# A change to a kernel

A Trainium2 kernel in Tile. Each change is traced through the code before it is run; then its result is given, and at the end why.

## The reference

~~~python
import math
import jax, jax.numpy as jnp
from jax import lax
import numpy as np
D_MODEL = 1024
BATCH = 1
SEQ = 1024
DEPTH = 1
CHUNK = 64
LEFT_CHUNKS = 8
BAND = (LEFT_CHUNKS + 1) * CHUNK
Q_BLOCK = 128
EPS = 1e-6
NEG = -1e30
A_HEADS = 8
A_HEAD_DIM = 64
A_WIDTH = A_HEADS * A_HEAD_DIM
REL_CLIP = 128
B_HEADS = 4
B_HEAD_DIM = 64
B_V_DIM = 2 * B_HEAD_DIM
B_QK_WIDTH = B_HEADS * 2 * B_HEAD_DIM
B_WIDTH = B_HEADS * B_V_DIM
T5_BUCKETS = 32
T5_MAX_DIST = 128
N_BRANCH = 2
D_FF = 2816
MIX_IN = 3 * A_WIDTH + 2 * B_QK_WIDTH + B_WIDTH + N_BRANCH * D_MODEL
SPLITS = list(np.cumsum([A_WIDTH, A_WIDTH, A_WIDTH, B_QK_WIDTH, B_QK_WIDTH, B_WIDTH]).tolist())
kernel_name = "hybrid_chunk_band_diff_attn_gated_macaron"
def rms_norm(x, g):
    xf = x.astype(jnp.float32)
    y = xf * lax.rsqrt(jnp.mean(xf * xf, axis=-1, keepdims=True) + EPS)
    return (y * g.astype(jnp.float32)).astype(x.dtype)
def swiglu_ffn(x, w_in, w_out):
    gate, up = jnp.split(x @ w_in, 2, axis=-1)
    return (jax.nn.silu(gate) * up) @ w_out
def t5_bucket(rel):
    nb = T5_BUCKETS // 2
    ret = jnp.where(rel > 0, nb, 0)
    n = jnp.abs(rel)
    max_exact = nb // 2
    nf = jnp.maximum(n, 1).astype(jnp.float32)
    large = max_exact + (jnp.log(nf / max_exact) / math.log(T5_MAX_DIST / max_exact)
                         * (nb - max_exact)).astype(jnp.int32)
    large = jnp.minimum(large, nb - 1)
    return ret + jnp.where(n < max_exact, n, large)
def chunked_band_attention(q, k, v, rel_table):
    b, s, h, d = q.shape
    nc = s // CHUNK
    qc = q.reshape(b, nc, CHUNK, h, d)
    pad = ((0, 0), (LEFT_CHUNKS * CHUNK, 0), (0, 0), (0, 0))
    kp = jnp.pad(k, pad).reshape(b, nc + LEFT_CHUNKS, CHUNK, h, d)
    vp = jnp.pad(v, pad).reshape(b, nc + LEFT_CHUNKS, CHUNK, h, d)
    kb = jnp.concatenate([kp[:, i:i + nc] for i in range(LEFT_CHUNKS + 1)], axis=2)
    vb = jnp.concatenate([vp[:, i:i + nc] for i in range(LEFT_CHUNKS + 1)], axis=2)
    sc = jnp.einsum('bcqhd,bckhd->bhcqk', qc, kb).astype(jnp.float32) * (d ** -0.5)
    qi = jnp.arange(CHUNK)[:, None]
    kj = jnp.arange(BAND)[None, :]
    rel = kj - LEFT_CHUNKS * CHUNK - qi
    bias = rel_table[:, jnp.clip(rel, -REL_CLIP, REL_CLIP) + REL_CLIP]
    sc = sc + bias[:, None].astype(jnp.float32)
    key_pos = (jnp.arange(nc)[:, None] - LEFT_CHUNKS) * CHUNK + jnp.arange(BAND)[None, :]
    sc = jnp.where((key_pos >= 0)[None, None, :, None, :], sc, NEG)
    p = jax.nn.softmax(sc, axis=-1).astype(v.dtype)
    o = jnp.einsum('bhcqk,bckhd->bcqhd', p, vb)
    return o.reshape(b, s, h * d)
def diff_attention(q, k, v, t5_table, lam, lambda_init, subln_g):
    b, s, h, _, d = q.shape
    nqb = s // Q_BLOCK
    qblocks = q.reshape(b, nqb, Q_BLOCK, h, 2, d).transpose(1, 0, 2, 3, 4, 5)
    key_pos = jnp.arange(s)
    key_chunk = key_pos // CHUNK
    scale = d ** -0.5
    def block(args):
        qblk, bi = args
        q_pos = bi * Q_BLOCK + jnp.arange(Q_BLOCK)
        sc = jnp.einsum('bqhrd,bkhrd->bhrqk', qblk, k).astype(jnp.float32) * scale
        bias = t5_table[:, t5_bucket(key_pos[None, :] - q_pos[:, None])]
        sc = sc + bias[None, :, None].astype(jnp.float32)
        allowed = key_chunk[None, :] <= (q_pos // CHUNK)[:, None]
        sc = jnp.where(allowed, sc, NEG)
        p = jax.nn.softmax(sc, axis=-1)
        attn = p[:, :, 0] - lam * p[:, :, 1]
        return jnp.einsum('bhqk,bkhe->bqhe', attn.astype(v.dtype), v)
    o = lax.map(block, (qblocks, jnp.arange(nqb)))
    o = o.transpose(1, 0, 2, 3, 4).reshape(b, s, h, 2 * d)
    o = rms_norm(o, subln_g) * (1.0 - lambda_init)
    return o.reshape(b, s, h * 2 * d)
def setup_inputs(seed: int = 0) -> dict:
    key = jax.random.key(seed)
    ks = jax.random.split(key, 24)
    def dense(k, shape, fan_in):
        return jax.random.normal(k, shape, jnp.float32) * (fan_in ** -0.5)
    def gain(k, shape):
        return 1.0 + 0.05 * jax.random.normal(k, shape, jnp.float32)
    L = DEPTH
    return {
        "x": jax.random.normal(ks[0], (BATCH, SEQ, D_MODEL), jnp.float32),
        "ffn1_norm": gain(ks[1], (L, D_MODEL)),
        "ffn1_w_in": dense(ks[2], (L, D_MODEL, 2 * D_FF), D_MODEL),
        "ffn1_w_out": dense(ks[3], (L, D_FF, D_MODEL), D_FF),
        "mix_norm": gain(ks[4], (L, D_MODEL)),
        "w_mix_in": dense(ks[5], (L, D_MODEL, MIX_IN), D_MODEL),
        "b_gate": 0.02 * jax.random.normal(ks[6], (L, N_BRANCH * D_MODEL), jnp.float32),
        "rel_bias_a": 0.1 * jax.random.normal(ks[7], (L, A_HEADS, 2 * REL_CLIP + 1), jnp.float32),
        "lambda_q1": 0.1 * jax.random.normal(ks[8], (L, B_HEAD_DIM), jnp.float32),
        "lambda_k1": 0.1 * jax.random.normal(ks[9], (L, B_HEAD_DIM), jnp.float32),
        "lambda_q2": 0.1 * jax.random.normal(ks[10], (L, B_HEAD_DIM), jnp.float32),
        "lambda_k2": 0.1 * jax.random.normal(ks[11], (L, B_HEAD_DIM), jnp.float32),
        "subln_g": gain(ks[12], (L, B_V_DIM)),
        "t5_bias": 0.1 * jax.random.normal(ks[13], (B_HEADS, T5_BUCKETS), jnp.float32),
        "w_branch_a": dense(ks[14], (L, A_WIDTH, D_MODEL), A_WIDTH),
        "w_branch_b": dense(ks[15], (L, B_WIDTH, D_MODEL), B_WIDTH),
        "w_o": dense(ks[16], (L, D_MODEL, D_MODEL), D_MODEL),
        "ffn2_norm": gain(ks[17], (L, D_MODEL)),
        "ffn2_w_in": dense(ks[18], (L, D_MODEL, 2 * D_FF), D_MODEL),
        "ffn2_w_out": dense(ks[19], (L, D_FF, D_MODEL), D_FF),
        "final_norm": gain(ks[20], (D_MODEL,)),
    }
def reference(x, ffn1_norm, ffn1_w_in, ffn1_w_out, mix_norm, w_mix_in, b_gate, rel_bias_a,
              lambda_q1, lambda_k1, lambda_q2, lambda_k2, subln_g, t5_bias,
              w_branch_a, w_branch_b, w_o, ffn2_norm, ffn2_w_in, ffn2_w_out, final_norm):
    b, s, _ = x.shape
    for li in range(DEPTH):
        x = x + 0.5 * swiglu_ffn(rms_norm(x, ffn1_norm[li]), ffn1_w_in[li], ffn1_w_out[li])
        u = rms_norm(x, mix_norm[li])
        proj = u @ w_mix_in[li]
        q_a, k_a, v_a, q_b, k_b, v_b, gate_logits = jnp.split(proj, SPLITS, axis=-1)
        y_a = chunked_band_attention(q_a.reshape(b, s, A_HEADS, A_HEAD_DIM),
                                     k_a.reshape(b, s, A_HEADS, A_HEAD_DIM),
                                     v_a.reshape(b, s, A_HEADS, A_HEAD_DIM),
                                     rel_bias_a[li])
        lambda_init = 0.8 - 0.6 * math.exp(-0.3 * li)
        lam = (jnp.exp(jnp.sum(lambda_q1[li].astype(jnp.float32) * lambda_k1[li].astype(jnp.float32)))
               - jnp.exp(jnp.sum(lambda_q2[li].astype(jnp.float32) * lambda_k2[li].astype(jnp.float32)))
               + lambda_init)
        y_b = diff_attention(q_b.reshape(b, s, B_HEADS, 2, B_HEAD_DIM),
                             k_b.reshape(b, s, B_HEADS, 2, B_HEAD_DIM),
                             v_b.reshape(b, s, B_HEADS, B_V_DIM),
                             t5_bias, lam, lambda_init, subln_g[li])
        g_a, g_b = jnp.split(jax.nn.sigmoid(gate_logits + b_gate[li]), 2, axis=-1)
        merged = g_a * (y_a @ w_branch_a[li]) + g_b * (y_b @ w_branch_b[li])
        x = x + merged @ w_o[li]
        x = x + 0.5 * swiglu_ffn(rms_norm(x, ffn2_norm[li]), ffn2_w_in[li], ffn2_w_out[li])
    return rms_norm(x, final_norm)
_drawn_inputs = setup_inputs
def setup_inputs(seed=0):
    import zlib
    import numpy as np
    out = dict(_drawn_inputs(seed))
    spreads = {}
    factors = {'b_gate': 8.0,
     'rel_bias_a': 8.0,
     'lambda_k1': 8.0,
     'lambda_q2': 8.0,
     'subln_g': 3.158,
     't5_bias': 2.675,
     'ffn2_norm': 3.146}
    for name, (base, spread) in spreads.items():
        noise = np.random.default_rng([zlib.crc32(name.encode()), seed]).standard_normal(out[name].shape)
        drawn = base * np.exp(spread * noise) if base else spread * noise
        out[name] = __import__('jax').numpy.asarray(drawn.astype(out[name].dtype))
    for name, factor in factors.items():
        out[name] = (out[name] * factor).astype(out[name].dtype)
    return out
~~~

## The kernel

This version passes the check below. Parts that the changes do not touch are left out, as marked.

~~~python
import math
from contextlib import ExitStack
import concourse.bass as bass
import concourse.tile as tile
from concourse import mybir
from concourse.masks import make_identity
from concourse._compat import with_exitstack
F32 = mybir.dt.float32
F32R = mybir.dt.float32r
AF = mybir.ActivationFunctionType
ALU = mybir.AluOpType
PSUM = bass.MemoryType.PSUM
DRAM = bass.MemoryType.DRAM
P = 128
S = 1024
D = 1024
NT = S // P
KT = D // P
HALF = 512
FF = 2816
NF = FF // P
NK = NF // 2
A_HEADS, A_DIM = 8, 64
B_HEADS, B_DIM = 4, 64
REL_CLIP = 128
EPS = 1e-6
BIG = 1e30
LAMBDA_INIT = 0.8 - 0.6 * math.exp(0.0)
QA, KA, VA, QB, KB, VB, GATE = 0, 512, 1024, 1536, 2048, 2560, 3072
# ... lines 30 to 37 left out
RAW, WU, TF, TT = 10, 10, 10, 3
WA = 640
EA = 768
WB = 1024
MIX = [n * 12 // 32 for n in range(32)] + [16]
HEADS = 5
SKEW = 32
EB = 1152
@with_exitstack
def hybrid_layer_kernel(ctx, tc, x, ffn1_norm, ffn1_w_in, ffn1_w_out, mix_norm, w_mix_in,
# ... lines 48 to 53 left out
    const = ctx.enter_context(tc.tile_pool(name="const", bufs=1))
    small = ctx.enter_context(tc.tile_pool(name="small", bufs=4))
    sb = ctx.enter_context(tc.tile_pool(name="sb", bufs=1))
    dram = ctx.enter_context(tc.tile_pool(name="dram", bufs=1, space=DRAM))
    def big(shape, name, dtype=F32R):
        return sb.tile(shape, dtype, tag="big", bufs=14, name=name)
    def raw_tile(shape, name="raw", dtype=F32):
        return sb.tile(shape, dtype, tag="raw", bufs=RAW, name=name)
    def unit(shape, name="unit"):
        return sb.tile(shape, F32R, tag="w", bufs=WU, name=name)
    def temp(shape, name="temp"):
        return sb.tile(shape, F32, tag="f", bufs=TF, name=name)
    def wtemp(shape, name, dtype=F32):
        return sb.tile(shape, dtype, tag="t", bufs=TT, name=name)
    def branch_unit(shape, name):
        return wtemp(shape, name, F32R)
    ident = const.tile([P, P], F32, name="ident")
    make_identity(nc, ident)
    junk = const.tile([P, D], mybir.dt.bfloat16, name="junk")
    neg_half = const.tile([P, 1], F32, name="neg_half")
    nc.vector.memset(neg_half, -0.5)
    def split(src, hi, lo, scale=None, on_pool=False):
        if scale is None:
            nc.scalar.copy(out=hi, in_=src)
        else:
            nc.scalar.activation(out=hi, in_=src, func=AF.Copy, scale=scale)
        h = hi.bitcast(F32)
        if scale is None:
            (nc.gpsimd if on_pool else nc.vector).tensor_tensor(out=lo, in0=src, in1=h, op=ALU.subtract)
        else:
            nc.vector.scalar_tensor_tensor(out=lo, in0=src, scalar=scale, in1=h,
                                           op0=ALU.mult, op1=ALU.subtract)
    def split_units(src, make=unit, on_pool=False):
        hi, lo = (make(list(src.shape), n) for n in ("whi", "wlo"))
        split(src, hi, lo, on_pool=on_pool)
        return hi, lo
    def add(out_, a, b, op=ALU.add):
        nc.vector.tensor_tensor(out=out_, in0=a, in1=b, op=op)
    def w_cols(w, c0, n, k0=0, nk=KT):
        return w.rearrange("(k p) f -> p k f", p=P)[:, k0:k0 + nk, c0:c0 + n]
    def load(src, tile_):
        nc.sync.dma_start(out=tile_, in_=src)
        return tile_
    def move(eng, dst, src):
        eng.dma_start(out=dst.bitcast(F32), in_=src.bitcast(F32))
    def mm3(ps, a, b, first, last, shared=False):
        nc.tensor.matmul(ps, a[0], b[0], start=first, stop=False, skip_group_check=shared)
        nc.tensor.matmul(ps, a[0], b[1], start=False, stop=False, skip_group_check=shared)
        nc.tensor.matmul(ps, a[1], b[0], start=False, stop=last, skip_group_check=shared)
    def load_gain(g, eng=nc.gpsimd):
        t = sb.tile([P, D], F32, tag="gain", bufs=1, name="gain")
        eng.dma_start(out=t, in_=g.partition_broadcast(P))
        return t
    def rsqrt(v, tag="r", bufs=4):
        r = small.tile([P, 1], F32, tag=tag, bufs=bufs, name="r")
        nc.gpsimd.tensor_tensor(out=r, in0=v, in1=neg_half, op=ALU.pow)
        return r
    def halves(xt):
        return [xt[:, :HALF], xt[:, HALF:]]
    def store_rows(dst, xt):
        for d in range(2):
            nc.sync.dma_start(out=dst[:, d * HALF:(d + 1) * HALF], in_=xt[d])
    PRODUCTS = (("A11", "B11", "q"), ("S1", "T1", "r"), ("A12", "B21", "s"), ("S2", "T2", "q"),
                ("S4", "B22", "r"), ("S3", "T3", "q"), ("A22", "N4", "q"))
    U_OPS = ("A11", "A12", "S1", "S2", "S3", "S4", "A22")
    def new_u(names):
        return {n: tuple(big([P, 4, HALF], f"{n}{c}") for c in "hl") for n in names}
    class Row:
        def __init__(self, x):
            self.x, self.ssq = x, small.tile([P, 2], F32, tag="rsq", bufs=10, name="rsq")
        def take(self, d=None):
            c = slice(0, D) if d is None else slice(d * HALF, (d + 1) * HALF)
            nc.scalar.activation(out=junk[:, :c.stop - c.start], in_=self.x[:, c], func=AF.Square, scale=D ** -0.5,
                                 accum_out=self.ssq[:, d or 0:(d or 0) + 1])
        def scale(self, gain):
            v = small.tile([P, 1], F32, tag="v", name="v")
            nc.vector.tensor_scalar(out=v, in0=self.ssq[:, 0:1], scalar1=EPS, scalar2=None, op0=ALU.add)
            nc.vector.scalar_tensor_tensor(out=self.x, in0=self.x, scalar=rsqrt(v), in1=gain,
                                           op0=ALU.mult, op1=ALU.mult)
        def take_right(self, gain):
            self.take(1)
            r = self.x[:, HALF:]
            add(r, r, gain[:, HALF:], ALU.mult)
        def scale_halves(self, gain):
            v = small.tile([P, 1], F32, tag="v", name="v")
            nc.vector.scalar_tensor_tensor(out=v, in0=self.ssq[:, 0:1], scalar=EPS, in1=self.ssq[:, 1:2],
                                           op0=ALU.add, op1=ALU.add)
            r = rsqrt(v)
            left, right = halves(self.x)
            nc.scalar.activation(out=right, in_=right, func=AF.Copy, scale=r)
            nc.vector.scalar_tensor_tensor(out=left, in0=left, scalar=r, in1=gain[:, :HALF],
                                           op0=ALU.mult, op1=ALU.mult)
    def put(u, name, t, rows, ps):
        tr = ps.tile([P, 4, P], F32, tag="tr", bufs=2, name="tr")
        for k in range(4):
            nc.tensor.transpose(tr[:, k, :], rows[:, k * P:(k + 1) * P], ident)
        split(tr, *(v[:, :, t * P:(t + 1) * P] for v in u[name]))
    def norm0(t, row0, u, ps):
        for d, name in enumerate(("A11", "A12")):
            put(u, name, t, halves(row0.x)[d], ps)
    def norm1a(t, row0, row1, u, ps):
        (a11, a12), (a21, a22) = halves(row0.x), halves(row1.x)
        s1 = temp([P, HALF], "s1")
        add(s1, a21, a22)
        add(a21, a11, a21, ALU.subtract)
        put(u, "S1", t, s1, ps)
        add(a11, s1, a11, ALU.subtract)
        add(a12, a12, a11, ALU.subtract)
        put(u, "S2", t, a11, ps)
        put(u, "S4", t, a12, ps)
    def norm1b(t, row1, u, ps):
        put(u, "S3", t, halves(row1.x)[0], ps)
        put(u, "A22", t, halves(row1.x)[1], ps)
    def weight_ops(blocks, shape):
        t = {}
        def diff(name, a, b):
            t[name] = wtemp(shape, name)
            add(t[name], a, b, ALU.subtract)
            return t[name]
        def get(name):
            if name == "T1":
                diff("T1", blocks["B12"], blocks["B11"])
            elif name == "T2":
                diff("T2", blocks["B22"], t["T1"])
            elif name == "T3":
                diff("T3", blocks["B22"], blocks["B12"])
            elif name == "N4":
                diff("N4", blocks["B21"], t["T2"])
            return split_units(t[name] if name in t else blocks[name])
        return get
    class Combine:
        def __init__(self, ps, shape, sink):
            self.ps, self.shape, self.sink, self.held, self.chains = ps, shape, sink, {}, {}
            self.spill = False
        def acc(self, m):
            name = "p" if self.spill and m == 0 else PRODUCTS[m][2]
            first = name not in self.chains
            if first:
                n = math.prod(self.shape[1:])
                full = self.ps.tile([P, HALF], F32, tag="mm", bufs=6, name="prod")[:, :n]
                self.chains[name] = (full if len(self.shape) == 2 else
                                     full.rearrange("p (a b) -> p a b", a=self.shape[1]))
            return self.chains[name], first
        def after(self, m, p):
            def hold(name):
                self.held[name] = temp(self.shape, name)
                nc.scalar.copy(out=self.held[name], in_=p)
            def give(name, th, blk):
                h = self.held[name]
                add(h, p, h)
                self.sink(th, blk, h)
            if self.spill and m == 0:
                hold("p1")
            elif self.spill and m < 4:
                name, args = (None, ("c22",), ("c11", 0, 0), ("c12",))[m][0], ((0, 0) if m == 2 else None)
                self.held[name] = temp(self.shape, name)
                add(self.held[name], p, self.held["p1"])
# ... lines 211 to 214 left out
            elif m in (0, 1, 3):
                hold(("c11", "c22", None, "c12")[m])
            elif m == 2:
                give("c11", 0, 0)
# ... lines 219 to 223 left out
    def flush():
        while later:
            later.pop()()
    class Pair:
        def __init__(self, w, c1, c2, u, ps, sink, spill=False):
            self.w, self.c, self.u = w, (c1, c2), u
            self.sums = Combine(ps, [P, HALF], sink)
            self.todo = list(range(len(PRODUCTS)))
            self.spill = spill
            self.sums.spill = spill
        def product(self, m, get):
            an, bn, _ = PRODUCTS[m]
            w = get(bn)
            acc, first = self.sums.acc(m)
            for k in range(4):
                mm3(acc, [v[:, k, :] for v in w], [v[:, k, :] for v in self.u[an]],
                    first and k == 0, k == 3, not first)
            self.sums.after(m, acc)
        def load(self, n):
            return load(w_cols(self.w, self.c[n], P), raw_tile([P, KT, P]))
        def head(self):
            r1 = self.load(0)
            get = weight_ops({"B11": r1[:, :4], "B21": r1[:, 4:]}, [P, 4, P])
            for m in (0, 2):
                self.product(m, get)
                self.todo.remove(m)
        def rest(self):
            r1, r2 = (self.load(n) for n in range(2))
            get = weight_ops({"B11": r1[:, :4], "B21": r1[:, 4:], "B12": r2[:, :4], "B22": r2[:, 4:]},
                             [P, 4, P])
            for n, m in enumerate(self.todo[:-1]):
                self.product(m, get)
                if n == 0:
                    flush()
            later.append(lambda: self.product(self.todo[-1], get))
    def run_all(gen):
        for _ in gen:
            pass
    def ffn_in(w_in, u, ps, extra=None):
        silu, hid = [], {}
        def put(name, i, src):
            nc.sync.dma_start(out=h_ops[name][i], in_=src)
# ... lines 266 to 301 left out
        for p in pairs[:HEADS]:
            p.head()
            yield
        for j, p in enumerate(pairs):
            if j < HEADS:
                keeps[j][0, 0] = load(begun[j], temp([P, HALF], "gb"))
            if extra and j in (5, 8, 11, 14):
                with tc.issue_after(silu[-1].ins):
                    next(extra, None)
            p.rest()
    OUT = {"P1": ("A11", "B11", "q", 0, 0), "P2": ("A12", "B21", "s", 0, 0), "P3": ("S4", "B22", "r", 0, 1),
           "P4": ("A22", "N4", "q", 1, 0), "P5": ("S1", "T1", "r", 1, 1), "P6": ("S2", "T2", "q", 0, 1),
           "P7": ("S3", "T3", "q", 1, 1)}
    FFN_ORDER = ("P1", "P5", "P6", "P3", "P7", "P2", "P4")
    WO_ORDER = ("P1", "P2", "P6", "P5", "P3", "P7", "P4")
    FFN_LOADS = {(0, 0): (("B11", 0, 8),), (0, 1): (("B11", 8, 11), ("B12", 0, 4)),
# ... lines 318 to 320 left out
    WO_LOADS = {(0, 0): (("B11", 0, 4), ("B21", 0, 4), ("B12", 0, 4), ("B22", 0, 4))}
    def out_projection(w_out, operand, order, loads, scale, x_src, x_dst, ps,
# ... lines 323 to 326 left out
        steps = []
        rows, whole = [[[None, None] for _ in range(4)] for _ in range(2)], [None] * 4
        def load_block(name, i0, i1):
            n = 2 if name == "B11" else 4
            for j0 in range(i0, i1, n):
                r = min(n, i1 - j0)
                b = raw_tile([P, 2, HALF], name) if n == 2 else big([P, 4, HALF], name, F32)
                nc.sync.dma_start(out=b[:, :r], in_=wv[int(name[1]) - 1][
                    :, j0:j0 + r, (int(name[2]) - 1) * HALF:int(name[2]) * HALF])
                for i in range(r):
                    blocks[name, j0 + i] = b[:, i, :]
# ... lines 338 to 350 left out
        def prepare(th, dh):
            for t in range(4):
                if th:
                    whole[t] = whole[t] or raw_tile([P, D], "xc")
                    rows[1][t] = halves(whole[t])
                elif t % 2 == 0 and rows[0][t][1 - dh] is None:
                    xu = big([P, 2, 2, HALF], "x", F32)
                    for n in range(4):
                        rows[0][t + n // 2][n % 2] = xu[:, n // 2, n % 2, :]
                load(x_src[4 * th + t][:, dh * HALF:(dh + 1) * HALF], rows[th][t][dh])
        for m, name in enumerate(order):
# ... lines 362 to 364 left out
            if first:
                banks[chain] = [ps.tile([P, HALF], F32, tag=tag, bufs=n, name="po") for tag, n in
# ... lines 367 to 400 left out
    def drams(n, shape, name, dtype=F32):
        return [dram.tile(shape, dtype, name=f"{name}{i}") for i in range(n)]
    def stored(name, i, c=slice(0, HALF)):
        if name != "A11":
            return load(h_ops[name][i][:, c], temp([P, c.stop - c.start], "ha"))
        if i % 4 == 0:
            stored.tile = big([P, 4, HALF], "ha", F32)
        return load(h_ops[name][i], stored.tile[:, i % 4, :])
    def renorm(x_dst, gain, u, ps, projection, extra_heads=0):
        row0, row1 = [], []
        def early():
            u.update(new_u(("A11", "A12")))
            for t in range(4):
                row0.append(Row(load(x_dst[t], raw_tile([P, D], "xt"))))
            for t in range(4):
                row0[t].take()
                row0[t].scale(gain)
                norm0(t, row0[t], u, ps)
        def mid(rows):
            for t in range(4):
                row1.append(Row(rows[t]))
                nc.sync.dma_start(out=x_dst[4 + t][:, HALF:], in_=rows[t][:, HALF:])
                row1[t].take_right(gain)
        def late(rows):
            u.update(new_u(("S1", "S2", "S4")))
            for t in range(4):
# ... lines 427 to 429 left out
                for _ in range(1 + extra_heads * (t == 0)):
                    next(projection, None)
                norm1a(t, row0[t], row1[t], u, ps)
            next(projection, None)
            u.update(new_u(("S3", "A22")))
            for t in range(4):
# ... lines 436 to 447 left out
    diag_a = dram.tile([A_HEADS, SKEW, EA], F32, name="diag_a")
    diag_b = dram.tile([B_HEADS, SKEW, EB], F32, name="diag_b")
    rows = lambda a: [a[t * P:(t + 1) * P, :] for t in range(NT)]
    gsub = const.tile([P, 1], F32, name="gsub")
    bg = const.tile([P, 16], F32, name="bg")
    neg_lam = const.tile([P, 1], F32, name="neg_lam")
    lams = []
    def setup(ps):
        def stage(shape, name):
            return sb.tile(shape, F32, tag="gain", bufs=1, name=name)
        def negate(dst, src):
            nc.gpsimd.tensor_scalar(out=dst, in0=src, scalar1=-1.0, scalar2=None, op0=ALU.mult)
        for q, k in ((lambda_q1, lambda_k1), (lambda_q2, lambda_k2)):
            qk = []
            for v in (q, k):
                vt = small.tile([P, B_DIM], F32, tag="lv", bufs=2, name="lv")
                nc.gpsimd.dma_start(out=vt, in_=v[0].partition_broadcast(P))
                qk.append(vt)
            dot = small.tile([P, 1], F32, tag="dot", name="dot")
            nc.vector.tensor_tensor_reduce(out=qk[0], in0=qk[0], in1=qk[1], scale=1.0, scalar=0.0,
                                           op0=ALU.mult, op1=ALU.add, accum_out=dot)
            lams.append(dot)
        nc.gpsimd.dma_start(out=gsub, in_=subln_g[0].rearrange("(p o) -> p o", o=1))
        nc.gpsimd.tensor_scalar(out=gsub, in0=gsub, scalar1=1.0 - LAMBDA_INIT, scalar2=None, op0=ALU.mult)
        bg_rows = stage([16, P], "bg_rows")
        nc.gpsimd.dma_start(out=bg_rows, in_=b_gate[0].rearrange("(j p) -> j p", p=P))
        trb = ps.tile([P, 4, P], F32, tag="tr", bufs=2, name="trb")
        nc.tensor.transpose(trb[:, 0, :16], bg_rows, ident[:16, :16])
        nc.vector.tensor_copy(out=bg, in_=trb[:, 0, :16])
        def spread(src, heads, n):
            return bass.AP(src.tensor, src.offset, [[n, heads], [0, P // heads], [1, n]])
        def write_rows(diag, heads, length, src, e0, e1):
            r = P // heads
            for c in range(SKEW // r):
                nc.gpsimd.dma_start(out=diag[:, c * r:(c + 1) * r, e0:e1], in_=src)
        yield
        ea = stage([P, EA], "ea")
        n_clip = EA - (2 * REL_CLIP + 1)
        nc.gpsimd.dma_start(out=ea[:, n_clip:], in_=spread(rel_bias_a[0], A_HEADS, 2 * REL_CLIP + 1))
        negate(ea[:, n_clip:], ea[:, n_clip:])
        nc.gpsimd.tensor_copy(out=ea[:, :n_clip], in_=ea[:, n_clip:n_clip + 1].to_broadcast([P, n_clip]))
        write_rows(diag_a, A_HEADS, EA, ea, 0, EA)
        yield
        tb = small.tile([P, 32], F32, tag="tb", bufs=1, name="tb")
        nc.gpsimd.dma_start(out=tb, in_=spread(t5_bias, B_HEADS, 32))
        for e0, e1 in ((0, EB - HALF), (EB - HALF, EB)):
            eb = stage([P, EB - HALF], "eb")
            for lo, hi, b in T5_RUNS:
                i0, i1 = max(lo + 1023, e0), min(hi + 1024, e1)
                if i0 < i1:
                    negate(eb[:, i0 - e0:i1 - e0], tb[:, b:b + 1].to_broadcast([P, i1 - i0]))
            write_rows(diag_b, B_HEADS, EB, eb[:, :e1 - e0], e0, e1)
            yield
    with tc.tile_pool(name="ps1", bufs=1, space=PSUM) as ps:
        u = new_u(U_OPS)
        gain = load_gain(ffn1_norm[0], nc.scalar)
        ffn1 = ffn_in(ffn1_w_in[0], u, ps, setup(ps))
        row0, row1 = [], []
        for t in range(4):
            row0.append(Row(load(rows(x)[t], raw_tile([P, D], "xt"))))
            row0[t].take()
            row0[t].scale(gain)
            norm0(t, row0[t], u, ps)
        for t in range(4):
            next(ffn1, None)
            row1.append(Row(load(rows(x)[4 + t], raw_tile([P, D], "xt"))))
            row1[t].take()
            row1[t].scale(gain)
            norm1a(t, row0[t], row1[t], u, ps)
        next(ffn1, None)
        for t in range(4):
            norm1b(t, row1[t], u, ps)
        run_all(ffn1)
        u2 = {}
        def project_v(br, c0):
            rw = [load(w_cols(w_mix, c0, HALF, 2 * r, 2), raw_tile([P, 2, HALF])) for r in range(4)]
            gets = [weight_ops({"B11": rw[q][:, :, :256], "B12": rw[q][:, :, 256:],
                                "B21": rw[2 + q][:, :, :256], "B22": rw[2 + q][:, :, 256:]},
                               [P, 2, 256]) for q in range(2)]
            def make_sink(a):
                def sink(th, blk, ap):
                    for s in range(2):
                        o = sb.tile([P, HALF], F32R, tag="f", bufs=TF, name="vo")
                        if br == 0:
                            hi = bass.AP(o.tensor, o.offset, [o.ap[0], [256, 2], [192, 2], [1, 64]])
                            lo = bass.AP(o.tensor, o[:, 64:65].offset, [o.ap[0], [256, 2], [64, 2], [1, 64]])
                            src = ap[:, s, :].rearrange("p (a b d) -> p a b d", a=2, b=2)
                        else:
                            hi, lo = (o.rearrange("p (h c d) -> p h c d", h=2, c=2)[:, :, c, :] for c in range(2))
                            src = ap[:, s, :].rearrange("p (h d) -> p h d", h=2)
                        split(src, hi, lo)
                        t = 4 * th + 2 * a + s
                        move(nc.sync, v_d[br][t * P:(t + 1) * P, blk * HALF:(blk + 1) * HALF], o)
                return sink
            ch = [Combine(ps, [P, 2, 256], make_sink(a)) for a in range(2)]
            for ms in ((0, 1), (2, 3), (4, 5), (6,)):
                ops = {}
                for a in range(2):
                    for m in ms:
                        an, bn, _ = PRODUCTS[m]
                        if a == 0:
                            ops[m] = [g(bn) for g in gets]
                        acc, first = ch[a].acc(m)
                        for s in range(2):
                            c = slice((2 * a + s) * P, (2 * a + s + 1) * P)
                            for k in range(4):
                                mm3(acc[:, s, :], [v[:, k, c] for v in u2[an]],
                                    [v[:, k % 2, :] for v in ops[m][k // 2]],
                                    first and s == 0 and k == 0, k == 3, not (first and s == 0))
                        ch[a].after(m, acc)
        def qk_sink(n):
            def sink(th, blk, ap):
                hi = sb.tile([P, HALF], F32R, tag="f", bufs=TF, name="qkh")
                own = (th, blk) != (1, 0)
                lo = ap if own else temp([P, HALF], "qkl")
                split(ap, hi, lo, scale=-0.125 if blk == 0 else None)
                lo = lo.bitcast(F32R)
                for c, v in enumerate((hi, lo)):
                    move(nc.sync, (k_d if blk else q_d)[n][c, :, th * HALF:(th + 1) * HALF], v)
            return sink
        def gate_sink(j):
            def sink(th, blk, ap):
                dst = ap if (th, blk) != (1, 0) else temp([P, HALF], "sig")
                nc.scalar.activation(out=dst, in_=ap, func=AF.Sigmoid, bias=bg[:, KT * blk + j:KT * blk + j + 1])
                nc.sync.dma_start(out=g_d[KT * blk + j][:, th * HALF:(th + 1) * HALF], in_=dst)
            return sink
        def mixer_in():
            pairs = []
            for n in range(8):
                q0, k0 = (QA, KA) if n < 4 else (QB, KB)
                pairs.append(Pair(w_mix, q0 + (n % 4) * P, k0 + (n % 4) * P, u2, ps, qk_sink(n)))
            pairs += [Pair(w_mix, GATE + j * P, GATE + D + j * P, u2, ps, gate_sink(j), j < 2) for j in range(KT)]
            for p in pairs[8:15]:
                p.head()
                yield
            for n, p in enumerate(pairs[10:15] + pairs[8:10] + pairs[:8] + pairs[15:]):
                p.rest()
                if n in (10, 11):
                    flush()
                    project_v(n - 10, (VA, VB)[n - 10])
        gain = load_gain(mix_norm[0])
        mix = mixer_in()
        out_projection(ffn1_w_out[0], stored, FFN_ORDER, FFN_LOADS, 0.5, rows(x), x_mid, ps,
                       *renorm(x_mid, gain, u2, ps, mix, 2))
        run_all(mix)
        flush()
    ys, last_y = [], []
    with tc.tile_pool(name="ps2", bufs=1, space=PSUM) as ps:
        e1, e2 = (small.tile([P, 1], F32, tag="le", bufs=2, name="le") for _ in range(2))
        nc.scalar.activation(out=e1, in_=lams[0], func=AF.Exp)
        nc.scalar.activation(out=e2, in_=lams[1], func=AF.Exp)
        nc.vector.tensor_tensor(out=e2, in0=e2, in1=e1, op=ALU.subtract)
        nc.vector.tensor_scalar(out=neg_lam, in0=e2, scalar1=-LAMBDA_INIT, scalar2=None, op0=ALU.add)
        def load_qkv(n):
            qs, ks, kl = (big([P, 2, S], name) for name in ("qs", "ks", "kl"))
            for c in range(2):
                half = slice(64 * c, 64 * c + 64)
                move(nc.sync, qs[half], q_d[n][c].rearrange("(h p) s -> p h s", p=64))
                for v, kt in enumerate((ks, kl)):
                    move(nc.sync, kt[half], k_d[n][v].rearrange("(h p) s -> p h s", p=64))
            vt = big([P, NT, 256], "vt")
            move(nc.sync, vt, v_d[n // 4].rearrange("(t p) c -> p t c", p=P)[:, :, (n % 4) * 256:(n % 4 + 1) * 256])
            return qs, ks, kl, vt
        def scores(qkv, h, i, k0, w):
            qs, ks, kl, _ = qkv
            n = 1 if w <= HALF else 2
            wc = w // n
            sc = ps.tile([P, 2, HALF], F32, tag="sc", bufs=2, name="sc")
            c = slice(i * P, (i + 1) * P)
            for m in range(n):
                kc = slice(k0 + m * wc, k0 + (m + 1) * wc)
                nc.tensor.matmul(sc[:, m, :wc], qs[:, h, c], ks[:, h, kc], start=True, stop=False)
                nc.tensor.matmul(sc[:, m, :wc], qs[:, h, c], kl[:, h, kc], start=False, stop=True)
            return sc[:, :n, :wc], n
        def softmax(sc, n, nb, dst, rs):
            mn = small.tile([P, 1], F32, tag="mn", name="mn")
            d3 = dst.rearrange("p (n w) -> p n w", n=n)
            nc.vector.tensor_tensor_reduce(out=d3, in0=sc, in1=nb.rearrange("p (n w) -> p n w", n=n),
                                           scale=1.0, scalar=3e38, op0=ALU.add, op1=ALU.min, accum_out=mn)
            nc.scalar.activation(out=dst, in_=dst, func=AF.Exp, bias=mn, scale=-1.0, accum_out=rs)
        def transpose_p(blocks):
            pt = ps.tile([P, 4, P], F32, tag="pt", bufs=2, name="pt")
            for b, p in enumerate(blocks):
                nc.tensor.transpose(pt[:, b, :], p, ident)
            return split_units(pt[:, :len(blocks), :].rearrange("p b q -> p (b q)"))
        def bias_rows(dst, diag, h, length, w):
            nc.gpsimd.memset(dst[:64, w - 64:], BIG)
            if diag is diag_a:
                nc.gpsimd.memset(dst[64:, :64], BIG)
            for p in range(0, P, SKEW):
                c0, c1 = (0, w - 64) if p < 64 else (64 if diag is diag_a else 0, w)
                nc.sync.dma_start(out=dst[p:p + SKEW, c0:c1],
                                  in_=bass.AP(diag.tensor, diag.offset + h * SKEW * length + P - 1 - p + c0,
                                              [[length - 1, SKEW], [1, c1 - c0]]))
        def run(jobs):
            live = []
            for job in list(jobs) + [None] * 4:
                if callable(job):
                    job()
                    continue
                for g in [job] + live[::-1] if job else live[::-1]:
                    next(g, None)
                live = (live + [job] if job else live)[-4:]
        def jobs_a(pr):
            ctx_ = {}
            def begin():
                ctx_["nb"] = big([P, 2, S], "nb", F32)
                for hh in range(2):
                    bias_rows(ctx_["nb"][:, hh, :WA], diag_a, 2 * pr + hh, EA, WA)
                ctx_["qkv"] = load_qkv(pr)
            def job(sb_, h):
                qkv, nb = (ctx_[n] for n in ("qkv", "nb"))
                vt = qkv[3]
                i0, i1 = 2 * sb_, 2 * sb_ + 1
                first = [max(0, i - 4) for i in (i0, i1)]
                slots = [(kb, s) for kb in range(first[1], i0 + 1) for s in range(2)]
                if first[0] < first[1]:
                    slots.append((first[0], 0))
                slots.append((i1, 1))
                pms = []
                for s, i in enumerate((i0, i1)):
                    w = (i - first[s] + 1) * P
                    sc, n = scores(qkv, h, i, first[s] * P, w)
                    pm = raw_tile([P, D], "pm")[:, :w]
                    rs = small.tile([P, 1], F32, tag="rs", name="rs")
                    softmax(sc, n, nb[:, h, WA - w:WA], pm, rs)
                    ri = small.tile([P, 1], F32, tag="ri", name="ri")
                    nc.vector.reciprocal(out=ri, in_=rs)
                    nc.gpsimd.tensor_tensor(out=pm, in0=pm, in1=ri.to_broadcast([P, w]), op=ALU.mult)
                    pms.append(pm)
                yield
                yield
                pts = []
                for u0 in range(0, len(slots), 4):
                    pts.append(transpose_p([pms[s][:, (kb - first[s]) * P:(kb - first[s] + 1) * P]
                                            for kb, s in slots[u0:u0 + 4]]))
                yield
                pv = ps.tile([P, 256], F32, tag="pv", bufs=2, name="pv")
                b = 0
                while b < len(slots):
                    kb, s = slots[b]
                    nq = 2 if b + 1 < len(slots) and slots[b + 1][0] == kb else 1
                    o = (b % 4) * P
                    for c in range(2):
                        nc.tensor.matmul(pv[:, s * P:(s + nq) * P], vt[:, kb, 128 * h:128 * h + 128],
                                         pts[b // 4][c][:, o:o + nq * P], start=(b == 0 and c == 0),
                                         stop=(b + nq == len(slots) and c == 1))
                    b += nq
                if h == 0:
                    ctx_["ysum"] = temp([P, 256], "ysum")
                ysum = ctx_["ysum"]
                rh, rl = slice(64 * h, 64 * h + 64), slice(64 - 64 * h, 128 - 64 * h)
                nc.scalar.copy(out=ysum[rh, :], in_=pv[rl, :])
                nc.vector.tensor_tensor(out=ysum[rh, :], in0=pv[rh, :], in1=ysum[rh, :], op=ALU.add)
                if h == 1:
                    y = sb.tile([P, 2, 256], F32R, tag="f", bufs=TF, name="ya")
                    split(ysum, y[:, 0, :], y[:, 1, :], on_pool=True)
                    move(nc.sync, y_d[pr][:, :, sb_ * 256:(sb_ + 1) * 256], y)
            return begin, [job(sb_, h) for sb_ in range(4) for h in range(2)]
        def load_y(n):
            ys.append(big([P, 2, S], "y"))
            move(nc.sync, ys[-1], y_d[n])
        def branch_a():
            for jj in range(KT // 2):
                wr = load(w_cols(w_branch_a[0], jj * 256, 256, 0, 4), sb.tile([P, 4, 256], F32, tag="gain", bufs=1, name="wa"))
                for j in (2 * jj, 2 * jj + 1):
                    w = split_units(wr[:, :, (j % 2) * P:(j % 2 + 1) * P], branch_unit)
                    for n in range(2):
                        c = slice(n * HALF, (n + 1) * HALF)
                        gl = load(g_d[j][:, c], temp([P, HALF], "gl"))
                        pb = ps.tile([P, HALF], F32, tag="pv", bufs=2, name="pb")
                        for k in range(4):
                            mm3(pb, [v[:, k, :] for v in w], [ys[k][:, v, c] for v in range(2)], k == 0, k == 3)
                        nc.vector.tensor_tensor(out=gl, in0=pb, in1=gl, op=ALU.mult)
                        nc.sync.dma_start(out=ta_d[j][:, c], in_=gl)
                        yield
        def jobs_b(hb, filler):
            ctx_ = {}
            def begin():
                if hb % 2 == 0:
                    nbs.append(big([P, 2, S], "nb", F32))
                    for hh in range(2):
                        bias_rows(nbs[-1][:, hh, :], diag_b, hb + hh, EB, WB)
                ctx_["nb"] = nbs[-1][:, hb % 2, :]
                ctx_["qkv"] = load_qkv(4 + hb)
            def job(i):
                qkv, nb = (ctx_[n] for n in ("qkv", "nb"))
                vt = qkv[3]
                w = (i + 1) * P
                pr, rs = [], []
                for r in range(2):
                    sc, n = scores(qkv, r, i, 0, w)
                    pm = raw_tile([P, WB], "pm")[:, :w]
                    s_ = small.tile([P, 1], F32, tag="rs", name="rs")
                    softmax(sc, n, nb[:, WB - w:], pm, s_)
                    pr.append(pm)
                    rs.append(s_)
                r1, r2 = (small.tile([P, 1], F32, tag="ri", name="ri") for _ in range(2))
                nc.vector.reciprocal(out=r1, in_=rs[0])
                nc.vector.reciprocal(out=r2, in_=rs[1])
                nc.vector.scalar_tensor_tensor(out=r2, in0=r2, scalar=neg_lam, in1=rs[0],
                                               op0=ALU.mult, op1=ALU.mult)
                nc.vector.scalar_tensor_tensor(out=pr[0], in0=pr[1], scalar=r2, in1=pr[0],
                                               op0=ALU.mult, op1=ALU.add)
                yield
                yield
                pts = []
                for b0 in range(0, i + 1, 4):
                    pts.append(transpose_p([pr[0][:, b * P:(b + 1) * P] for b in range(b0, min(b0 + 4, i + 1))]))
                if hb > 1:
                    next(filler, None)
                yield
                pv = ps.tile([P, 256], F32, tag="pv", bufs=2, name="pv")
                for kb in range(i + 1):
                    c = slice((kb % 4) * P, (kb % 4 + 1) * P)
                    pt = pts[kb // 4]
                    nc.tensor.matmul(pv, pt[0][:, c], vt[:, kb, :], start=kb == 0, stop=False)
                    nc.tensor.matmul(pv[:, 0:P], pt[1][:, c], vt[:, kb, 0:P], start=False, stop=kb == i)
                o1 = temp([P, P], "o1")
                nc.scalar.activation(out=o1, in_=pv[:, P:], func=AF.Copy, scale=r1)
                o2 = temp([P, P], "o2")
                nc.scalar.activation(out=o2, in_=pv[:, :P], func=AF.Copy, scale=r1)
                nc.gpsimd.tensor_tensor(out=o1, in0=o1, in1=o2, op=ALU.add)
                sq = temp([P, P], "sq")
                v = small.tile([P, 1], F32, tag="v", name="v")
                nc.vector.tensor_tensor_reduce(out=sq, in0=o1, in1=o1, scale=1.0 / P, scalar=EPS,
                                               op0=ALU.mult, op1=ALU.add, accum_out=v)
                dg = small.tile([P, P], F32, tag="dg", bufs=2, name="dg")
                nc.gpsimd.tensor_tensor(out=dg, in0=ident, in1=rsqrt(v).to_broadcast([P, P]), op=ALU.mult)
                yield
                tr = ps.tile([P, 4, P], F32, tag="pt", bufs=2, name="try")
                nc.tensor.matmul(tr[:, 0, :], o1, dg, start=True, stop=True)
                c = slice(i * P, (i + 1) * P)
                if hb == 3:
                    if i == 0:
                        last_y.append(big([P, 2, S], "y"))
                    y = last_y[0][:, :, c]
                else:
                    y = sb.tile([P, 2, P], F32R, tag="f", bufs=TF, name="yb")
                split(tr[:, 0, :], y[:, 0, :], y[:, 1, :], scale=gsub)
                if hb < 3:
                    move(nc.sync, y_d[4 + hb][:, :, c], y)
            return begin, [job(i) for i in range(NT)]
        nbs = []
        filler = branch_a()
        a, b = [jobs_a(pr) for pr in range(4)], [jobs_b(hb, filler) for hb in range(4)]
        loads = {(0, 0): (a[0], b[0]), (0, 4): (a[1],), (1, 0): (b[1],), (1, 4): (a[2],), (2, 4): (a[3],), (3, 2): (b[2],)}
        jobs, mixed = [], b[0][1] + b[1][1]
        for pr in range(4):
            for n, job in enumerate(a[pr][1]):
                jobs += [l[0] for l in loads.get((pr, n), ())] + [job]
                done = 8 * pr + n + 1
                want = MIX[done]
                while 16 - len(mixed) < want:
                    jobs.append(mixed.pop(0))
        jobs += [lambda n=n: load_y(n) for n in range(4)] + b[2][1][:2] + [b[3][0]] + b[2][1][2:]
        jobs += b[3][1][:4] + [lambda n=n: load_y(n) for n in range(4, 7)] + b[3][1][4:]
        run(jobs)
        ys.extend(last_y)
        for _ in filler:
            pass
    with tc.tile_pool(name="ps3", bufs=1, space=PSUM) as ps:
        mo = {n: big([P, 4, HALF], f"m{n}", F32) for n in U_OPS}
        for jj in range(KT // 2):
            wr = load(w_cols(w_branch_b[0], jj * 256, 256, 0, 4), raw_tile([P, 4, 256]))
            for odd in range(2):
                j = 2 * jj + odd
                w = split_units(wr[:, :, odd * P:(odd + 1) * P], branch_unit)
                for th in range(2):
                    c = slice(th * HALF, (th + 1) * HALF)
                    gl = load(g_d[KT + j][:, c], temp([P, HALF], "gl"))
                    ta = load(ta_d[j][:, c], temp([P, HALF], "tA"))
                    pb = ps.tile([P, HALF], F32, tag="mm", bufs=6, name="pb")
                    for k in range(4):
                        mm3(pb, [v[:, k, :] for v in w], [ys[4 + k][:, v, c] for v in range(2)], k == 0, k == 3)
                    nc.vector.tensor_tensor(out=gl, in0=pb, in1=gl, op=ALU.mult)
                    if (odd, th) == (0, 1):
                        a21 = ta
                    else:
                        m = mo["A12" if odd and not th else "A22" if odd else "A11"][:, jj, :]
                    add(a21 if (odd, th) == (0, 1) else m, gl, ta)
            a11, a12, a22, s1, s2, s3, s4 = (mo[n][:, jj, :] for n in ("A11", "A12", "A22", "S1", "S2", "S3", "S4"))
            add(s1, a21, a22)
            add(s2, s1, a11, ALU.subtract)
            nc.gpsimd.tensor_tensor(out=s3, in0=a11, in1=a21, op=ALU.subtract)
            nc.gpsimd.tensor_tensor(out=s4, in0=a12, in1=s2, op=ALU.subtract)
        gain = load_gain(ffn2_norm[0])
        u3 = {}
        ffn2 = ffn_in(ffn2_w_in[0], u3, ps)
        out_projection(w_o[0], lambda n, i, c=slice(0, HALF): mo[n][:, i, c], WO_ORDER, WO_LOADS, 1.0, x_mid, x_mix, ps,
                       *renorm(x_mix, gain, u3, ps, ffn2))
        run_all(ffn2)
        gain_f = load_gain(final_norm)
        def finish2(t, row):
            nc.sync.dma_start(out=out[t * P:(t + 1) * P, :], in_=row.x)
        row1 = []
        def early2():
            for t in range(4):
                row = Row(load(x_part[t], raw_tile([P, D], "xt")))
                row.take()
                row.scale(gain_f)
                finish2(t, row)
        def mid2(rows):
            for t in range(4):
                row1.append(Row(rows[t]))
                row1[t].take_right(gain_f)
        def late2(rows):
            for t in range(4):
                row1[t].take(0)
                row1[t].scale_halves(gain_f)
                finish2(4 + t, row1[t])
        out_projection(ffn2_w_out[0], stored, FFN_ORDER, FFN_LOADS, 0.5, x_mix, x_part, ps,
                       early2, mid2, late2, True)
_INS = ['x', 'ffn1_norm', 'ffn1_w_in', 'ffn1_w_out', 'mix_norm', 'w_mix_in', 'b_gate', 'rel_bias_a',
        'lambda_q1', 'lambda_k1', 'lambda_q2', 'lambda_k2', 'subln_g', 't5_bias', 'w_branch_a',
        'w_branch_b', 'w_o', 'ffn2_norm', 'ffn2_w_in', 'ffn2_w_out', 'final_norm']
_OUTS = [((1, S, D), 'float32')]
def kernel(**inputs):
    import numpy as _np
    import concourse.bacc as _bacc
    import concourse.tile as _tile
    from concourse import mybir as _mybir
    from concourse.bass_utils import run_bass_kernel_spmd as _run
    nc = _bacc.Bacc("TRN2", target_bir_lowering=False, num_devices=1)
    arrays, args = {}, []
    for name in _INS:
        a = _np.ascontiguousarray(inputs[name])
        arrays[f"in_{name}_dram"] = a
        args.append(nc.dram_tensor(f"in_{name}_dram", a.shape, _mybir.dt.from_np(a.dtype), kind="ExternalInput").ap())
    for i, (shape, dtype) in enumerate(_OUTS):
        dt = _mybir.dt.from_np(_np.dtype(dtype))
        args.append(nc.dram_tensor(f"out_{i}_dram", shape, dt, kind="ExternalOutput").ap())
    with _tile.TileContext(nc, schedule_with_timeline_sim=True) as tc:
        hybrid_layer_kernel(tc, *args)
    r = _run(nc, [arrays], core_ids=[0])
    got = tuple(r.results[0][f"out_{i}_dram"] for i in range(len(_OUTS)))
    return got[0]
~~~

## The check

Each version is built for the chip and then run in the instruction-level simulator with its race detector on. The run must end, and the outputs must be finite and agree with the reference within bounds. A version can fail by a data race, a semaphore race, a deadlock, NaN or inf, wrong values, a read of memory that it has not written, or a refusal by the build. The simulator fills memory that was never written with NaN and refuses most reads of bytes that still belong to an earlier tile. Tile gives a tile its slot at its first write; tiles of one tag take their slots in the order in which the code first writes them, while other ready work may be reordered; a deadlock over slots is found when the kernel is built.

## Change 1, to the kernel above

~~~diff
--- before.py
+++ after.py
@@ -641,13 +641,13 @@
                                               [[length - 1, SKEW], [1, c1 - c0]]))
         def run(jobs):
             live = []
-            for job in list(jobs) + [None] * 4:
+            for job in list(jobs) + [None] * 5:
                 if callable(job):
                     job()
                     continue
                 for g in [job] + live[::-1] if job else live[::-1]:
                     next(g, None)
-                live = (live + [job] if job else live)[-4:]
+                live = (live + [job] if job else live)[-5:]
         def jobs_a(pr):
             ctx_ = {}
             def begin():
@@ -775,6 +775,7 @@
                 dg = small.tile([P, P], F32, tag="dg", bufs=2, name="dg")
                 nc.gpsimd.tensor_tensor(out=dg, in0=ident, in1=rsqrt(v).to_broadcast([P, P]), op=ALU.mult)
                 yield
+                yield
                 tr = ps.tile([P, 4, P], F32, tag="pt", bufs=2, name="try")
                 nc.tensor.matmul(tr[:, 0, :], o1, dg, start=True, stop=True)
                 c = slice(i * P, (i + 1) * P)
@@ -801,7 +802,7 @@
                 while 16 - len(mixed) < want:
                     jobs.append(mixed.pop(0))
         jobs += [lambda n=n: load_y(n) for n in range(4)] + b[2][1][:2] + [b[3][0]] + b[2][1][2:]
-        jobs += b[3][1][:4] + [lambda n=n: load_y(n) for n in range(4, 7)] + b[3][1][4:]
+        jobs += b[3][1][:6] + [lambda n=n: load_y(n) for n in range(4, 7)] + b[3][1][6:]
         run(jobs)
         ys.extend(last_y)
         for _ in filler:
~~~

### Trace

1. Hunks in order.
 - `run`: the trailing `None` count goes 4→5 and `live` is cut to 5 instead of 4, so each job gets six `next` calls.
 - `jobs_b.job`: one more `yield` between the write of `dg` and the `tr` matmul. Across it live `o1` (tag "f", 10 slots) and `dg` (tag "dg", 2 slots); after it come `tr` ("pt", 2 banks), `yb` ("f") or `last_y` ("big", 14 slots), and the store to `y_d`.
 - job list: `load_y(4..6)` moves from after four to after six `b[3]` jobs, touching "big" order and `y_d[4..6]`.

2. Stage count. A B job now runs scores, nothing, transposes, pv/`dg`, nothing, `tr`: six calls. A job started at step t gets one call at t, then one per step while in `live`, up to t+5. That is six. The last job, at step L, gets calls at L+1..L+5 from the five `None`s; `live` does not shrink on `None`. A jobs still finish on their fourth call, and `next(g, None)` absorbs the rest. No tail is lost.

3. Order inside step t: job t scores, t-2 transposes, t-3 pv and `dg`, t-4 nothing, t-5 `tr`. With consecutive B jobs, `dg(t-3)` is written in code before `tr(t-5)` reads `dg(t-5)`, while `dg(t-4)` also waits. Three are live on two slots. Is that a cycle?

4. `dg(t-3)` needs the slot of `dg(t-5)`, freed by `nc.tensor.matmul(tr[:, 0, :], o1, dg, ...)` of t-5. That matmul needs `o1(t-5)`, `dg(t-5)` (both finished two steps earlier) and a "pt" bank. The bank comes after the "pt" tiles of job t-2, which are emptied by `split_units` into "w" units. Those units may wait on the pv matmuls of t-4, which need "pv" banks freed by the `o1`/`o2` activations. None of these reads `dg(t-3)`; its only reader is `tr(t-3)` at step t+2. So the matmul of t-5 is ready work that can go while `dg(t-3)` waits. No cycle closes.

5. Does the wait block an earlier need through GpSimd order? The pool work that `tr(t-5)` and the transposes of t-2 need (`o1` add, `dg(t-5)`, the A job's `pm` multiply at step t-2) is coded before `dg(t-3)`. The operand splits use ScalarE and VectorE. Nothing on that chain sits behind the waiting write.
 Does the unchanged code already wait on something coded later? Two A jobs with ten slots make 6+6 "w" units on ten slots, the newer job's written before the older job's pv reads. Slot waits on later-coded readers are therefore possible here already.

6. Tag "f": held at the worst point are `o1(t-5)`, `o1(t-4)`, perhaps `ysum`; new ones are `gl`, `o1`, `o2`, `sq` of t-3: seven of ten. `yb(t-5)` then makes eight. Even if the slots went strictly in rotation, `o1(t-3)` would wait on `o1(t-5)`, freed by a matmul that writes PSUM only. Closed. `v` and `r` have four slots and no longer life beyond the `dg` write.

7. `y_d` order. The last `b[2]` job starts at step T; its store now comes at T+5. `b[3]` jobs occupy T+1..T+6 before `load_y(4)`, so `y_d[6]` is fully written in code before the read; four jobs would have stopped at T+4. `y_d[5]` comes from `b[1]`, eight `b[2]` jobs earlier. `load_y(0..3)`: `MIX[31]` = 11 and `MIX[32]` = 16, so five B jobs follow the last A job, whose store is three steps later. Closed.

8. "big" order. `last_y` is first written by `b[3]` job 0 at T+6, now before `load_y(4..6)`, earlier after them. Live then: ys 0..3 (4), nb (1), `b[3]` qkv (4), `last_y` (1) =10; `b[2]` qkv had its last pv at T+3. Three loads make 13 of 14. Even with `b[2]` qkv unreleased, `last_y` would be the fourteenth, and that release depends on neither. The list order of `ys` stays 0..3, 4..6, then `ys.extend(last_y)`, so `ys[4+k]` keeps its meaning.

9. PSUM: "sc" 4 banks, "pt" 2, "pv" 2, unchanged. `filler` is still advanced at stage 3, so its first use follows `load_y(3)`. The Trainium skill requires cross-engine accesses to one bank to be ordered; `tr` keeps its own bank and tracked accesses.

10. Weighed: the riskiest access is the third `dg` on two slots. It is closed by the `tr` matmul of t-5, whose inputs all predate the waiting write, at some cost in overlap. The store-before-load count holds with one job to spare. The forecast is a pass, the remaining doubt lying in the slot wait.

Verdict before the run: it passes the check (chance of passing: 85 in 100).

### Result

The version passed the check. It also gave the right result on a Trainium2 chip.

## Why change 1 passed

A near version produced NaN or inf:

~~~text
NonfiniteError: y6_223 has 32768 nan elements, 12.5%
~~~

From that version to this one:

~~~diff
--- before.py
+++ after.py
@@ -803,5 +803,5 @@
                     jobs.append(mixed.pop(0))
         jobs += [lambda n=n: load_y(n) for n in range(4)] + b[2][1][:2] + [b[3][0]] + b[2][1][2:]
-        jobs += b[3][1][:4] + [lambda n=n: load_y(n) for n in range(4, 7)] + b[3][1][4:]
+        jobs += b[3][1][:6] + [lambda n=n: load_y(n) for n in range(4, 7)] + b[3][1][6:]
         run(jobs)
         ys.extend(last_y)
~~~

The place most easily broken is the DRAM round trip through `y_d[6]`. With the extra `yield`, a B job started at step t stores on its sixth call, at t+5. The last `b[2]` job starts at step T and so stores its `y_d[6]` block at T+5, during the fifth `b[3]` job. `load_y(6)` stands in the job list, and Tile orders a load only after writes coded before it.

With `b[3][1][:6]` the loads follow step T+6, one job after the last store. In the near version `b[3][1][:4]` puts them after T+4, so the last column block of `y_d[6]` is read before its store is coded.

The message fits exactly: `y_d[6]` is moved whole into a `[P, 2, S]` tile of 262144 elements, and one block of `P` columns is 128 × 2 × 128 = 32768, or 12.5%. The name `y6_223` is likely `y_d[6]`; its creating line is left out. The deciding rule comes from the code, with the check's statement that unwritten memory holds NaN.

The kernel before the change stored at T+4, on the fourth `b[3]` job, so its `[:4]` was just enough. The third `dg` on two slots costs only a wait, since the `tr` matmul freeing the oldest has inputs coded earlier.

The trace in hindsight. The forecast was right. Step 7 decided it: store at T+5, six `b[3]` jobs before `load_y(4)`, and "four jobs would have stopped at T+4", which the near version confirms. Step 10 ranked the `dg` slots as the riskiest access; the near run shows the store-before-load order breaking, which step 10 also counted, "with one job to spare". The build and run settle the remaining doubt in steps 4 and 5 about slot waits, where step 5 argued partly from the unchanged code's 12 "w" units on ten slots.

To carry over. When a stage is added to a software pipeline whose last stage stores to DRAM, recount at which step the final store is coded and check that every load of that buffer placed in the job list still comes after it.
